# A change to a kernel

A Trainium2 kernel in raw Bass. Each change is traced through the code before it is run; then its result is given, and at the end why.

## The inputs

From the reference program:

~~~python
D_MODEL = 1024
BATCH = 1
SEQ = 1024
DEPTH = 1
BLOCK = 128
FOX_HEADS = 8
FOX_HD = 64
SWA_HEADS = 8
SWA_KV = 2
SWA_HD = 64
WINDOW = 128
POOL_WINDOWS = (2, 4, 8, 16)
POOL_GROUPS = 4
POOL_GW = 128
POOL_W = POOL_GROUPS * POOL_GW
CONV_W = 512
CONV_K = 31
N_BRANCH = 4
PEER_HEADS = 8
PEER_DQ = 256
N_KEYS = 128
N_EXPERTS = N_KEYS * N_KEYS
PEER_TOPK = 16
PEER_CHUNK = 128
LN_EPS = 1e-5
ALPHA = (2 * DEPTH) ** 0.25
BETA = (8 * DEPTH) ** -0.25
IN_SIZES = (FOX_HEADS * FOX_HD, FOX_HEADS * FOX_HD, FOX_HEADS * FOX_HD, FOX_HEADS,
            SWA_HEADS * SWA_HD, SWA_KV * SWA_HD, SWA_KV * SWA_HD,
            POOL_W, 2 * CONV_W, N_BRANCH * D_MODEL)
D_IN = 3 * FOX_HEADS * FOX_HD + FOX_HEADS + SWA_HEADS * SWA_HD + 2 * SWA_KV * SWA_HD + POOL_W + 2 * CONV_W + N_BRANCH * D_MODEL
kernel_name = "fox_pool_conv_swa_peer_deepnorm_hybrid"
_drawn_inputs = setup_inputs
def setup_inputs(seed: int = 0) -> dict:
    key = jax.random.key(seed)
    ks = jax.random.split(key, 32)
    n = lambda k, shape: jax.random.normal(k, shape, jnp.float32)
    L, D = DEPTH, D_MODEL
    return {
        "x": n(ks[0], (BATCH, SEQ, D)),
        "w_in": n(ks[1], (L, D, D_IN)) * D ** -0.5,
        "b_f": 3.0 + 0.5 * n(ks[2], (L, FOX_HEADS)),
        "swa_sinks": 0.5 * n(ks[3], (L, SWA_HEADS)),
        "pool_w": n(ks[4], (L, POOL_GROUPS, POOL_GW, POOL_GW)) * POOL_GW ** -0.5,
        "pool_scale": 1.0 + 0.1 * n(ks[5], (L, POOL_W)),
        "dw_w": n(ks[6], (L, CONV_K, CONV_W)) * CONV_K ** -0.5,
        "dw_b": 0.02 * n(ks[7], (L, CONV_W)),
        "conv_ln_g": 1.0 + 0.1 * n(ks[8], (L, CONV_W)),
        "conv_ln_b": 0.02 * n(ks[9], (L, CONV_W)),
        "p_fox": n(ks[10], (L, FOX_HEADS * FOX_HD, D)) * (FOX_HEADS * FOX_HD) ** -0.5 * BETA,
        "p_swa": n(ks[11], (L, SWA_HEADS * SWA_HD, D)) * (SWA_HEADS * SWA_HD) ** -0.5 * BETA,
        "p_pool": n(ks[12], (L, POOL_W, D)) * POOL_W ** -0.5 * BETA,
        "p_conv": n(ks[13], (L, CONV_W, D)) * CONV_W ** -0.5 * BETA,
        "w_out": n(ks[14], (L, D, D)) * D ** -0.5 * BETA,
        "ln1_g": 1.0 + 0.1 * n(ks[15], (L, D)),
        "ln1_b": 0.02 * n(ks[16], (L, D)),
        "peer_wq": n(ks[17], (L, D, PEER_HEADS * PEER_DQ)) * D ** -0.5,
        "peer_k1": n(ks[18], (L, N_KEYS, PEER_DQ // 2)) * (PEER_DQ // 2) ** -0.5,
        "peer_k2": n(ks[19], (L, N_KEYS, PEER_DQ // 2)) * (PEER_DQ // 2) ** -0.5,
        "peer_u": n(ks[20], (L, N_EXPERTS, D)) * D ** -0.5,
        "peer_v": n(ks[21], (L, N_EXPERTS, D)) * BETA,
        "ln2_g": 1.0 + 0.1 * n(ks[22], (L, D)),
        "ln2_b": 0.02 * n(ks[23], (L, D)),
    }
def setup_inputs(seed=0):
    import zlib
    import numpy as np
    out = dict(_drawn_inputs(seed))
    spreads = {}
    factors = {'swa_sinks': 3.414, 'dw_b': 3.362, 'conv_ln_b': 4.731, 'ln2_b': 2.923}
    for name, (base, spread) in spreads.items():
        noise = np.random.default_rng([zlib.crc32(name.encode()), seed]).standard_normal(out[name].shape)
        drawn = base * np.exp(spread * noise) if base else spread * noise
        out[name] = __import__('jax').numpy.asarray(drawn.astype(out[name].dtype))
    for name, factor in factors.items():
        out[name] = (out[name] * factor).astype(out[name].dtype)
    return out
~~~

## The kernel

This version passes the check below. Parts that the changes do not touch are left out, as marked.

~~~python
from contextlib import ExitStack
import concourse.bass as bass
from concourse import mybir
import numpy as np
ALU = mybir.AluOpType
ACT = mybir.ActivationFunctionType
AX = mybir.AxisListType
F32 = mybir.dt.float32
F16 = mybir.dt.float16
BF16 = mybir.dt.bfloat16
U32 = mybir.dt.uint32
P = 128
D = 1024
T = 1024
KD = D // P
NCH = T // P
H = 8
HD = 64
CK = 31
NB = 4
TOPK = 16
NKEY = 128
NSEL = H * TOPK
NEXP = NKEY * NKEY
ND = NCH // 2
DT = ND * P
NU = 2
NV = 8
DENSE_AT = [90, 96, 102, 108]
SC = 0.125
EPS = 1e-5
ALPHA = 2.0 ** 0.25
WS = 256.0
RWS = 1.0 / WS
B_T = 25
B_ALL = 30
S_PO, S_QS, S_QF, S_KF, S_KS, S_VF, S_VS = 0, 4, 8, 12, 16, 17, 21
S_CA, S_CG = S_QF, S_KF
NSLOT = 22
S_X1 = 12
S_WOF = 20
S_WO = 0
CW = 256
NQ = D // CW
def await_ge(eng, sem, value):
    eng.wait_ge(sem, value)
    if not isinstance(value, int):
        eng.nop(nofuse=True)
def mm3(pe, out, a_hi, a_lo, b_hi, b_lo, first, last):
    pe.matmul(out, a_hi, b_hi, start=first, stop=False)
    pe.matmul(out, a_hi, b_lo, start=False, stop=False)
    return pe.matmul(out, a_lo, b_hi, start=False, stop=last)
def project(nc, ctx, M, A):
    sem = lambda n: ctx.enter_context(nc.semaphore(n))
# ... lines 55 to 76 left out
    def _(sp):
        for b in range(2):
            sp.dma_start(wf[b][:], A["w_t"][b]).then_inc(w_in[b], 16)
        for i in range(4):
            sp.dma_start(xf[:, 2 * i:2 * i + 2], A["x_t"][:, 2 * i:2 * i + 2]).then_inc(x_in[i], 16)
        for dst, src in M["const_loads"]:
            sp.dma_start(dst, src).then_inc(c_in, 16)
        with sp.Fori(1, B_ALL // 2) as i:
            for s in range(2):
                sp.wait_ge(w_ready, 2 * i + (s - 1))
                sp.dma_start(wf[s][:], A["w_t"][bass.ds(2 * i + s, 1)].rearrange("o p k c -> p (o k) c")
                             ).then_inc(w_in[s], 16)
    @block.scalar
    def _(act):
        def split(b, s):
            act.wait_ge(w_in[s], b * 8 + (16 - 8 * s))
            act.activation(wh[s][:], wf[s][:], ACT.Copy, scale=WS)
            act.activation(wf[s][:], wf[s][:], ACT.Copy, scale=WS).then_inc(w_scaled, 1)
        def evacuate(b, s, slot):
            for half in range(2):
                act.wait_ge(unit_done, 2 * b + (half + 1))
                act.activation(Tt[:, bass.ds(slot, 1), half * 512:half * 512 + 512].rearrange(
                    "p o c -> p (o c)"), ps[:, 2 * s + half, :], ACT.Copy, scale=RWS).then_inc(evac, 1)
        def pool_high(g):
            act.wait_ge(pool_mm, g + 1)
            act.activation(yT_pool[:, g, :, 0, :], ps[:, 4 + 2 * (g % 2):6 + 2 * (g % 2), :].rearrange(
                "p a (b c) -> p (a b) c", b=4), ACT.Copy, scale=cv[:, 3, g:g + 1]).then_inc(pool_hi, 1)
# ... lines 104 to 162 left out
    def _(pool):
        for s in range(2):
            pool.wait_ge(w_scaled, s + 1)
            nc.gpsimd.tensor_tensor(wl[s][:], wf[s][:], wh[s][:], ALU.subtract).then_inc(w_ready, 1)
        with pool.Fori(1, B_ALL // 2) as i:
            for s in range(2):
                await_ge(pool, w_scaled, 2 * i + (s + 1))
                nc.gpsimd.tensor_tensor(wl[s][:], wf[s][:], wh[s][:], ALU.subtract).then_inc(w_ready, 1)
        pool.wait_ge(f_split, 1)
        nc.gpsimd.tensor_tensor(M["fwl"][:], M["fwf"][:], M["fwh"][:], ALU.subtract).then_inc(f_lo, 1)
# ... lines 173 to 190 left out
        def block_of(b, s, by_token, first=False):
            pe.wait_ge(w_ready, b + 1)
            for half in range(2):
                if not first:
                    pe.wait_ge(evac, 2 * b + (half - 3))
                unit(s, half, by_token, first)
        def mix_windows(g):
            pe.wait_ge(win, g + 1)
            for half in range(2):
                m = pe.matmul(ps[:, 4 + 2 * (g % 2) + half, :], M["pw"][:, g, :],
                              Tt[:, S_PO + g, 512 * half:512 * half + 512], start=True, stop=True)
            m.then_inc(pool_mm, 1)
# ... lines 203 to 240 left out
    def _(dve):
# ... lines 242 to 270 left out
        for g in range(4):
# ... lines 272 to 280 left out
            R = bufs[(g + 1) % 2]
# ... lines 282 to 309 left out
def attention(nc, ctx, M, A):
    sem = lambda n: ctx.enter_context(nc.semaphore(n))
# ... lines 312 to 315 left out
    NU = len(units)
    groups = []
    fox_groups, y_group = {}, {}
    for u in range(NU + 2):
        if u < NU:
            q = units[u][1]
            fox_groups[u] = []
            for a in range(0, q + 1, 4):
                fox_groups[u].append(len(groups))
                groups.append(("p", u, a, min(4, q + 1 - a)))
        if u >= 3 and u % 2:
            y_group[u - 2] = len(groups)
            groups.append(("y",) + units[u - 2][:2])
    sp_groups, sy_group = {}, {}
    for n in range(NCH + 1):
        if n < NCH:
            sp_groups[n] = []
            for a in range(0, 16, 4):
                sp_groups[n].append(len(groups))
                groups.append(("sp", n, a, 4))
        if n:
            sy_group[n - 1] = len(groups)
            groups.append(("sy", n - 1))
    f_abs, f_exp, f_ln, f_z, f_c = (sem(n) for n in "f_abs f_exp f_ln f_sig f_cum".split())
    cb_mm, cb_done = sem("decay_mm"), sem("decay_copied")
# ... lines 341 to 348 left out
    def group_free(eng, g):
        if g >= 2:
            eng.wait_ge(t_copied[g % 2], g // 2)
    def copied(ins, g):
        ins.then_inc(t_copied[g % 2], 1)
    def scores_bank(u):
        return 2 * (u % 2)
    @block.scalar
    def _(act):
# ... lines 358 to 392 left out
        for u in range(NU + 3):
            if u < NU:
                W = (units[u][1] + 1) * P
# ... lines 396 to 403 left out
        def swa_exps(n):
            k0 = P if n == 0 else 0
            act.wait_ge(ws_max, 2 * n + 2)
            if n >= 1:
                act.wait_ge(t_done, sp_groups[n - 1][-1] + 1)
            act.activation(M["es"][:], M["snb"][:], ACT.Exp).then_inc(ws_exp, 1)
            for h in range(H):
                act.activation(M["sp"][:, h, k0:], ps[:, h // 2, 256 * (h % 2) + k0:256 * (h % 2) + 256],
                               ACT.Exp, scale=SC, bias=M["wnb"][:, h:h + 1],
                               accum_out=M["wrs"][:, h:h + 1]).then_inc(ws_exp, 1)
# ... lines 414 to 423 left out
    def _(pe):
        def scores(u):
            j, q, r = units[u]
            b0 = scores_bank(u)
            W = (q + 1) * P
# ... lines 429 to 432 left out
            for c in range(0, W, 512):
                w = min(512, W - c)
                m = pe.matmul(ps[:, b0 + c // 512, 0:w], qs, Tt[lo:lo + HD, S_KF + j, c:c + w],
                              start=True, stop=c + w < W)
# ... lines 437 to 460 left out
        def values(u):
            j, q, r = units[u]
            for g in fox_groups[u]:
                pe.wait_ge(t_copied[g % 2], g // 2 + 1)
            if u >= 2:
                pe.wait_ge(y_done, u - 1)
            for b in range(q + 1):
                m = pe.matmul(ps[:, 6 + u % 2, 0:HD], pt[u % 2][:, b, :],
                              Tt[:, S_VF + j, b * P + r * HD:b * P + r * HD + HD], start=b == 0, stop=b == q)
            m.then_inc(pv, 1)
# ... lines 471 to 490 left out
        def swa_scores(n):
            k0 = P if n == 0 else 0
            for h in range(H):
                r, j = h // 4, h % 4
                lo = r * HD
                out = ps[:, h // 2, 256 * (h % 2) + k0:256 * (h % 2) + 256]
                pe.matmul(out, Tt[lo:lo + HD, S_QS + j, n * P:n * P + P],
                          Tt[lo:lo + HD, S_KS, (n - 1) * P + k0:(n + 1) * P], start=True, stop=False)
                m = pe.matmul(out, M["slope"][:, h, :], M["swa_mask"][:, k0:], start=False, stop=True)
            m.then_inc(ws_done, 1)
# ... lines 501 to 529 left out
    def _(dve):
# ... lines 531 to 536 left out
        dve.wait_ge(f_ln, 1)
        nc.vector.scalar_tensor_tensor(fz[:], fz[:], 0.0, ft[:], ALU.min, ALU.subtract).then_inc(f_z, 1)
        nc.vector.memset(M["ones_t"][:], 1.0).then_inc(f_z, 1)
        dve.wait_ge(f_z, 2)
# ... lines 541 to 571 left out
        def finish(u):
            j, q, r = units[u]
            dve.wait_ge(p_done, u + 1)
            nc.vector.reciprocal(rsum[:, u % 4:u % 4 + 1], rsum[:, u % 4:u % 4 + 1])
            dve.drain()
            dve.wait_ge(pv, u + 1)
            c = q * P + r * HD
            nc.vector.tensor_scalar(Tt[:, S_QF + j, c:c + HD], ps[:, 6 + u % 2, 0:HD],
                                    rsum[:, u % 4:u % 4 + 1], None, ALU.mult).then_inc(y_done, 1)
        dve.wait_ge(cb_done, 2 * H)
        for u in range(NU + 3):
            if u < NU:
                j, q, r = units[u]
                W = (q + 1) * P
# ... lines 586 to 589 left out
                nc.vector.tensor_tensor_reduce(
                    sb[u % 3][:, 0:W], ps[:, b0:b0 + 2, :].rearrange("p a b -> p (a b)")[:, 0:W],
                    cb[:, 2 * j + r, 0:W], -SC, 3e38, ALU.add, ALU.min, nb[:, u % 4:u % 4 + 1]).then_inc(s_read, 1)
            if 1 <= u <= NU:
                for g in fox_groups[u - 1]:
# ... lines 595 to 599 left out
        def swa_max(n):
            k0 = P if n == 0 else 0
            dve.wait_ge(ws_done, n + 1)
            nc.vector.tensor_reduce(M["wmx"][:], ps[:, 0:4, :].rearrange("p a (b c) -> p (a b) c", b=2)[:, :, k0:],
                                    AX.X, ALU.max)
            dve.drain()
            nc.vector.scalar_tensor_tensor(M["wnb"][:], M["wmx"][:], SC, M["sinks"][:], ALU.mult, ALU.max)
            dve.drain()
            nc.vector.tensor_tensor(M["snb"][:], M["sinks"][:], M["wnb"][:], ALU.subtract).then_inc(ws_max, 1)
            dve.drain()
            nc.vector.tensor_scalar(M["wnb"][:], M["wnb"][:], -1.0, None, ALU.mult).then_inc(ws_max, 1)
        def swa_finish(n):
            dve.wait_ge(ws_pv, n + 1)
            for r in range(2):
                ins = nc.vector.tensor_tensor(
                    Tt[:, S_QS:S_QS + 4, n * P + r * HD:n * P + r * HD + HD],
                    ps[:, 6, 256 * r:256 * r + 256].rearrange("p (a b) -> p a b", a=4),
                    M["wden"][:, 4 * r:4 * r + 4].rearrange("p (a o) -> p a o", o=1).to_broadcast([P, 4, HD]),
                    ALU.mult)
            ins.then_inc(ws_y, 1)
# ... lines 620 to 638 left out
def merge(nc, ctx, M, A):
    sem = lambda n: ctx.enter_context(nc.semaphore(n))
# ... lines 641 to 665 left out
        def split(i, s):
            act.wait_ge(s_in[s], 8 * i + (16 - 8 * s))
            act.activation(sh[s][:], sf[s][:], ACT.Copy, scale=WS)
            act.activation(sf[s][:], sf[s][:], ACT.Copy, scale=WS).then_inc(scaled, 1)
        def strips(cq, last):
            for b in range(NB):
                if b < NB - 1 or not last:
                    act.wait_ge(free, 32 * cq + (8 * b + 4))
                    split(4 * cq + (b + 1), (b + 1) % 2)
                for c in range(NCH):
                    i = 32 * cq + (8 * b + c)
                    act.wait_ge(gate_mm, i + 1)
                    act.wait_ge(free, i + 1)
                    act.activation(sg[c % 4][:], ps[:, c % 4, 0:CW], ACT.Sigmoid, scale=RWS).then_inc(gate, 1)
# ... lines 680 to 687 left out
    def _(pool):
        def low(i, s):
            await_ge(pool, scaled, 2 * i + s)
            nc.gpsimd.tensor_tensor(sl[s][:], sf[s][:], sh[s][:], ALU.subtract).then_inc(ready, 1)
        pool.wait_ge(ready, 1)
        low(0, 1)
        with pool.Fori(1, NQ * NB // 2) as i:
            for s in range(2):
                low(i, s)
# ... lines 697 to 724 left out
            for b in range(NB):
                for c in range(NCH):
                    i = 32 * cq + (8 * b + c)
                    out = Tt[:, S_X1 + c, bass.ds(cq * CW, CW)]
                    dve.wait_ge(gate, i + 1)
                    dve.wait_ge(y_mm, i + 1)
                    if b == 0:
                        nc.vector.scalar_tensor_tensor(out, ps[:, 4 + c % 4, 0:CW], RWS, sg[c % 4][:],
                                                       ALU.mult, ALU.mult).then_inc(free, 1)
                    else:
                        nc.vector.scalar_tensor_tensor(tmp[c % 2][:], ps[:, 4 + c % 4, 0:CW], RWS, sg[c % 4][:],
                                                       ALU.mult, ALU.mult).then_inc(free, 1)
                        dve.wait_ge(free, i + 5)
                        nc.vector.tensor_tensor(out, out, tmp[c % 2][:], ALU.add)
SEQ = [("m", 0), ("m", 1), ("m", 2), ("x", 0), ("m", 3), ("x", 1), ("m", 4), ("x", 2), ("m", 5), ("x", 3),
       ("m", 6), ("x", 4), ("m", 7), ("x", 5), ("x", 6), ("x", 7)]
M_STEP = {c: i for i, (kind, c) in enumerate(SEQ) if kind == "m"}
X_STEP = {c: i for i, (kind, c) in enumerate(SEQ) if kind == "x"}
GS = 4096.0
ROOT_GUESS = float(0x5F3759DF)
NROW = 2 * ND * NSEL
CHOICES = [0, 1, 3, 5, 2, 7, 4, 6]
NT = 136
WINDOW_AT = [28, 40, 52, 68]
NPRE = 80
GB = 8
NG = NEXP // P // GB
COMPUTED = [3, 5, 7, 9, 11, 13]
NPR, NVT, NHT, NUT = 20, 8, 4, 4
ROW_FUSED = 296
def block_order():
    early = iter(range(NPRE))
    late = iter(range(NPRE, NEXP // P))
    return [next(late if j // GB in COMPUTED else early) for j in range(NEXP // P)]
BLOCK = block_order()
def ring_tables():
    last = {s: -1 for s in range(5)}
    slot, use, prev, count = [], [], [], {s: 0 for s in range(7)}
    for n in range(NROW):
        if n == 64:
            last[5], last[6] = 48, 49
        s = min(last, key=lambda k: (last[k], k))
        prev.append(last[s])
        last[s] = n
        count[s] += 1
        slot.append(s)
        use.append(count[s])
    return slot, use, prev
R_SLOT, R_USE, R_PREV = ring_tables()
def pass_rows():
    cost = [41.0 if 1 <= h <= 24 else 27.4 for h in range(2 * NG)]
    total = sum(cost[:31])
    rows, at = [], 0.0
    for h in range(2 * NG + 1):
        rows.append(int(ROW_FUSED + (NROW - 2 - ROW_FUSED) * min(at / total, 1.0)))
        at += cost[min(h, 31)]
    return rows
PASS_ROW = pass_rows()
def product_rows():
    done = 12
    at = {}
    for j in range(done):
        at.setdefault(ROW_FUSED + 2 + 2 * j, []).append(j)
    for h in range(2 * NG):
        s, hf = divmod(h, 2)
        nxt = s + 1 in COMPUTED
        upto = min(GB * (s + 1) + 6 if nxt and not hf else GB * (s + 2) + (2 if not hf else 4), NEXP // P)
        a, b = PASS_ROW[h], PASS_ROW[h + 1]
        new = list(range(done, upto))
        for i, j in enumerate(new):
            at.setdefault(max(a + 6 + (b - a - 4) * i // max(len(new), 1), ROW_FUSED + 2 + 2 * j), []).append(j)
        done = max(done, upto)
    return at
PRODUCT_AT = product_rows()
PRODUCT_ROW = {j: n for n, js in PRODUCT_AT.items() for j in js}
SUM_AT = {min(PASS_ROW[h + 1] + 5, NROW + h): h for h in range(2 * NG - 1)}
def prefix_loads(j):
    return sum(1 for i in range(NHT, j + 1) if i % NHT == j % NHT and BLOCK[i] < NPRE)
H_LOAD_AT = {}
for _j in range(NHT, NEXP // P):
    if BLOCK[_j] < NPRE:
        H_LOAD_AT.setdefault(min(PRODUCT_ROW[_j - NHT] + 8, NROW - 1), []).append(_j)
GELU_HID = {g: next(h for h in range(2 * NG) if PASS_ROW[h + 1] > 256 * g + 128 or h == 2 * NG - 1)
            for g in range(1, ND)}
FOUR = {320: 4, 520: 6}
EXP_LATE = {c: next(h for h in range(2 * NG) if PASS_ROW[h + 1] > n + 62) for n, c in FOUR.items()}
def spread(first, rows, lead=0):
    n = NT - lead
    return {first + i: (lead + n * i // rows, lead + n * (i + 1) // rows) for i in range(rows)}
def choice_rows():
    at = {}
    def put(c, table):
        for n, (a, b) in table.items():
            at.setdefault(n, []).append((c, a, b))
    put(1, spread(3, 38))
    put(3, spread(44, 38))
    put(5, spread(86, 38))
    put(2, spread(128 + 34, 12))
    put(7, spread(128 + 109, 17))
    put(4, spread(320, 62))
    put(6, spread(520, 62))
    return at
CHOICE_AT = choice_rows()
ONEHOT_AT = {}
for _w, _n in enumerate((128, 128 + 46, 128 + 78, 256)):
    for _q in range(32):
        ONEHOT_AT.setdefault(_n + _q, []).append((_w, _q))
D_ROWS = {X_STEP[3]: (0, 8), X_STEP[4]: (8, 16), X_STEP[5]: (16, 24), X_STEP[6]: (24, 32), X_STEP[7]: (32, 40)}
def ffn(nc, ctx, M, A, out):
    sem = lambda n: ctx.enter_context(nc.semaphore(n))
    Tt, ps, ident = M["T"], M["ps"], M["ident"]
    big, hl, ln, stage, sco = (M[n] for n in "big hl ln stage sco".split())
    mp = big[:].bitcast(F16).rearrange("p (h k n) -> p h k n", h=2, k=KD)
    wst = big[:].rearrange("p (i t) -> p i t", t=P)
    pr = [big[:, DT * j:DT * j + DT] for j in range(NPR)]
    vt = [big[:, DT * (NPR + j):DT * (NPR + j) + DT] for j in range(NVT)]
    ht = [big[:, DT * (NPR + NVT + j):DT * (NPR + NVT + j) + DT] for j in range(NHT)]
    hp = [[hl[:, a, b, :] for b in range(2)] for a in range(2)]
    acc = [hl[:, a, :, :].rearrange("p b c -> p (b c)").bitcast(F32) for a in range(2)]
    hout = [ln[:, i // 2, DT * (i % 2):DT * (i % 2) + DT] for i in range(4)]
    sc = sco[:].rearrange("p (b n) -> p b n", n=NKEY)
    oh = sco[:].rearrange("p (e a) -> p e a", a=16)
    wo = Tt[:, S_WO:S_WO + 8, :].bitcast(F16).rearrange("p k (h c) -> p k h c", h=2)
    wof = [Tt[:, S_WOF + i, :] for i in range(2)]
    wqt = [Tt[:, 10 + i, :] for i in range(2)]
    xin = [Tt[:, 8 + i, :] for i in range(2)]
    x1t = Tt[:, 0:4, :].rearrange("p a (b t) -> p (a b) t", b=2)
    ut = [Tt[:, 4 + i, :].rearrange("p (k e) -> p k e", k=KD) for i in range(NUT)]
    o2 = Tt[:, 17, :].bitcast(F16).rearrange("p (s t n) -> p s t n", s=4, t=4)
    ah = Tt[:, 19, :].bitcast(F16).rearrange("p (s t n) -> p s t n", s=4, t=4)
    o1 = stage[:, 1024:2048].bitcast(F16).rearrange("p (s t n) -> p s t n", s=4, t=4)
    half_sum = [stage[:, DT * t:DT * t + DT] for t in range(4)]
    dense = [Tt[:, 13 + 2 * d, :] for d in range(ND)]
    again = [sco[:, 0:D], sco[:, D:2 * D]]
    ring = [Tt[:, i, :] for i in (10, 11, 20, 21)] + [M["extra"][:]] + xin
# ... lines 860 to 872 left out
    turned, t_hi, t_lo, mix, summed, normed = (sem(n) for n in "turned t_hi t_lo mix_mm summed normed".split())
    s_mm, s_out, s_stored, x1_stored = (sem(n) for n in "s_mm s_out s_stored x1_stored".split())
    sc_in, sc_free, exp_in, exp_out = (sem(n) for n in "sc_in sc_free exp_in exp_out".split())
    chosen, picked = sem("chosen"), sem("picked")
    landed = [sem(f"landed{i}") for i in range(7)]
    used = sem("rows_used")
    hid_gelu = sem("hid_gelu")
    dense_mm, dense_out = sem("dense_turned"), sem("dense_x1t")
    u_in = [sem(f"u_in{i}") for i in range(NUT)]
    h_mm, h_out = sem("h_mm"), sem("h_out")
# ... lines 883 to 893 left out
    def t_src(c):
        return x1[c]
    @block.sync
    def _(sp):
# ... lines 898 to 905 left out
        for b in range(2, 2 * H):
            sp.wait_ge(fold_mm, 2 * b - 2)
            sp.dma_start(wqt[b % 2], A["w_qt"][b]).then_inc(wq_in[b % 2], 16)
            if b < KD:
                sp.wait_ge(wo_ready, b - 1)
                sp.dma_start(wof[b % 2], A["w_o"][b]).then_inc(wo_in[b % 2], 16)
        for i, (kind, c) in enumerate(SEQ):
            if kind == "m":
                if c + 2 < NCH:
                    sp.wait_ge(summed, c + 1)
                    sp.dma_start(xin[c % 2], A["x"][P * (c + 2):P * (c + 3)]).then_inc(x_in[c % 2], 16)
                if c % 2:
                    sp.wait_ge(normed, c + 1)
                    sp.dma_start(A["x1"][c // 2], x1[c]).then_inc(x1_stored, 16)
            else:
                sp.wait_ge(s_out, 4 * c + 4)
                sp.dma_start(A["scores"][c], stage[:]).then_inc(s_stored, 16)
                if c == 0:
                    sp.wait_ge(s_stored, 16)
                    sp.dma_start(sco[:], A["scores"][0]).then_inc(sc_in, 16)
                elif c == 2:
                    sp.wait_ge(sc_free, 1)
                    sp.dma_start(sco[:], A["scores"][1]).then_inc(sc_in, 16)
        sp.wait_ge(x1_stored, 16 * ND)
        sp.wait_ge(s_stored, 16 * NCH)
        def choice_load(k):
            sp.wait_ge(sc_free, k)
            sp.dma_start(sco[:], A["scores"][CHOICES[k]]).then_inc(sc_in, 16)
        def weights_store(w):
            sp.wait_ge(w_out, 32 * w + 32)
            for a in range(4):
                sp.dma_start(A["weights"][32 * a:32 * a + 32, :, P * w:P * w + P].rearrange("b e t -> e b t"),
                             wst[:, 32 * a:32 * a + 32, :]).then_inc(w_st, 16)
        choice_load(2)
        choice_load(3)
        choice_load(4)
        weights_store(0)
        choice_load(5)
        weights_store(1)
        weights_store(2)
        choice_load(6)
        weights_store(3)
        def weights_load(j):
            if j < NEXP // P:
                sp.dma_start(pr[j % NPR], A["weights"][BLOCK[j]]).then_inc(w_in[j // 4 % (NPR // 4)], 16)
        def value_load(h, i):
            if h < 2 * NG:
                s, hf = divmod(h, 2)
                sp.dma_start(vt[i], A["v_blocks"][BLOCK[GB * s + i], :, DT * hf:DT * hf + DT]).then_inc(v_in[i // 2], 16)
        sp.wait_ge(w_st, 64 * ND)
        for j in range(4):
            weights_load(j)
            b = BLOCK[j]
            sp.wait_ge(h_st[b % 4], 16 * (b // 4 + 1))
            sp.dma_start(ht[j], A["h"][b]).then_inc(h_first, 16)
            value_load(0, j)
        for j in range(4, GB):
            weights_load(j)
            value_load(0, j)
        for j in range(GB, NPR):
            weights_load(j)
        for i in range(4):
            sp.wait_ge(h_st[i], 16 * (NPRE // 4))
        sp.dma_start(ln[:], A["ln"][:, 2:4]).then_inc(ln_in, 16)
        for h in range(2 * NG):
# ... lines 971 to 976 left out
            if h == 26:
                sp.wait_ge(sc_free, NCH)
                for d in range(2):
                    sp.dma_start(again[d], A["x1"][d]).then_inc(again_in, 16)
        for d in range(ND):
            sp.wait_ge(dense_done, d + 1)
            c = 2 * d + 1
            sp.dma_start(out[P * c:P * c + P, :], dense[d]).then_inc(stored, 16)
            if d < 2:
                sp.dma_start(again[d], A["x1"][d + 2]).then_inc(again_in, 16)
        sp.wait_ge(stored, 16 * ND)
        sp.wait_ge(sparse_stored, 16 * ND)
        sp.wait_ge(again_in, 16 * ND)
    @block.gpsimd
    def _(pool):
        def finished(g):
            c = 2 * g
            pool.wait_ge(sparse_done, g + 1)
            pool.dma_start(out[P * c:P * c + P, :], x1[c]).then_inc(sparse_stored, 16)
        for n in range(NROW):
# ... lines 997 to 1012 left out
            for j in H_LOAD_AT.get(n, ()):
                b = BLOCK[j]
                pool.wait_ge(p_done, j - NHT + 1)
                pool.dma_start(ht[j % NHT], A["h"][b]).then_inc(h_in[j % NHT], 16)
        finished(ND - 1)
    @block.tensor
    def _(pe):
        def turn(i):
            kind, c = SEQ[i]
            if i:
                pe.wait_ge(t_lo, i)
            if kind == "x":
                pe.wait_ge(normed, c + 1)
            for k in range(KD):
                m = pe.transpose(ps[:, k // 4, P * (k % 4):P * (k % 4) + P], x1[c][:, P * k:P * k + P], ident[:])
            m.then_inc(turned, 1)
        def fold(b):
            pe.wait_ge(wq_in[b % 2], 16 * (b // 2 + 1))
            for a in range(2):
                u = 2 * b + a
                if u >= 4:
                    pe.wait_ge(fold_lo, u - 3)
                for j in range(4):
                    k = 4 * a + j
                    m = pe.matmul(ps[:, 4 + u % 4, P * j:P * j + P], wqt[b % 2][:, P * k:P * k + P], kt[:, b % 2, :],
                                  start=True, stop=True)
                m.then_inc(fold_mm, 1)
# ... lines 1040 to 1052 left out
        def scored(i, c):
            pe.wait_ge(t_lo, i + 1)
            for q in range(4):
                u = 4 * c + q
                if u >= 2:
                    pe.wait_ge(s_out, u - 1)
                for k in range(KD):
                    tok = slice(P * k, P * k + P)
                    col = slice(512 * q, 512 * q + 512)
                    m = mm3(pe, ps[:, 6 + u % 2, :], hp[i % 2][0][:, tok], hp[i % 2][1][:, tok], mp[:, 0, k, col],
                            mp[:, 1, k, col], k == 0, k == KD - 1)
                m.then_inc(s_mm, 1)
# ... lines 1065 to 1068 left out
        pe.wait_ge(fold_lo, 4 * KD)
        for i, (kind, c) in enumerate(SEQ):
            if i + 1 < len(SEQ):
                turn(i + 1)
            (mixed if kind == "m" else scored)(i, c)
        for d in range(ND):
            if d >= 2:
                pe.wait_ge(dense_out, d - 1)
            for k in range(KD):
                m = pe.transpose(ps[:, 2 + 2 * (d % 2) + k // 4, P * (k % 4):P * (k % 4) + P],
                                 x1[2 * d + 1][:, P * k:P * k + P], ident[:])
            m.then_inc(dense_mm, 1)
        pe.wait_ge(dense_out, ND)
        pe.wait_ge(s_out, 4 * NCH)
        def table_block(u):
            pe.wait_ge(u_in[u % NUT], 16 * (u // NUT + 1))
            if u >= 4:
                pe.wait_ge(h_out, u - 3)
            bank = (4 if u < NPRE else 0) + u % 4
            for k in range(KD):
                m = pe.matmul(ps[:, bank, :], ut[u % NUT][:, k, :], x1t[:, k, :], start=k == 0, stop=k == KD - 1)
            m.then_inc(h_mm, 1)
        def turn_picks(w):
            pe.wait_ge(picked, w + 1)
            if w:
                pe.wait_ge(tri_out, w)
            for f in range(3):
                m = pe.transpose(ps[:, 0, P * f:P * f + P], pick[:, w % 2, f, :], ident[:])
            m.then_inc(tri_mm, 1)
        def weight_group(w, q):
            n = 32 * w + q
            pe.wait_ge(a_done, n + 1)
            if n >= 3:
                pe.wait_ge(w_out, n - 2)
            for t in range(4):
                dst = ps[:, 1 + n % 3, P * t:P * t + P]
                pe.matmul(dst, o2[:, n % 4, t, :], ah[:, n % 4, t, :], start=True, stop=False)
                m = pe.matmul(dst, o2[:, n % 4, t, :], o1[:, n % 4, t, :], start=False, stop=True)
            m.then_inc(w_mm, 1)
        for u in range(NPRE):
            for w, at in enumerate(WINDOW_AT):
                if u == at - 1:
                    turn_picks(w)
                if at <= u < at + 8:
                    for q in range(4 * (u - at), 4 * (u - at) + 4):
                        weight_group(w, q)
            table_block(u)
        pe.wait_ge(w_out, 32 * ND)
        pe.wait_ge(tri_out, ND)
        pe.wait_ge(h_out, NPRE)
        for h in range(2 * NG):
            s, hf = divmod(h, 2)
            if h:
                pe.wait_ge(v_out, 4 * h)
            for i in range(GB):
                j = GB * s + i
                pe.wait_ge(v_in[i // 2], 32 * h + 32)
                pe.wait_ge(p_done, j + 1)
                for t in range(ND):
                    m = pe.matmul(ps[:, 4 + t, :], pr[j % NPR][:, P * t:P * t + P], vt[i], start=i == 0,
                                  stop=i == GB - 1)
                m.then_inc(v_mm, 1)
            if 1 <= h <= 24:
                for u in range(NPRE + 2 * h - 2, NPRE + 2 * h):
                    table_block(u)
    @block.scalar
    def _(act):
        def high(i):
            act.wait_ge(turned, i + 1)
            if i >= 2:
                kind, c = SEQ[i - 2]
                act.wait_ge(*((mix, c + 1) if kind == "m" else (s_mm, 4 * c + 4)))
            act.activation(hp[i % 2][0], ps[:, 0:2, :].rearrange("p a b -> p (a b)"), ACT.Copy).then_inc(t_hi, 1)
        def exps(k):
            act.wait_ge(exp_in, k + 1)
            act.activation(gx[:], gx[:], ACT.Exp).then_inc(exp_out, 1)
        high(0)
        for b in range(2 * H):
# ... lines 1147 to 1152 left out
            if b < KD:
                if b >= 2:
                    act.wait_ge(wo_in[b % 2], 16 * (b // 2))
                act.activation(wo[:, b, 0, :], wof[b % 2], ACT.Copy, scale=WS).then_inc(wo_high, 1)
        for i, (kind, c) in enumerate(SEQ):
            if i + 1 < len(SEQ):
                high(i + 1)
            if kind == "x":
                for q in range(4):
                    act.wait_ge(s_mm, 4 * c + q + 1)
                    if c and q == 0:
                        act.wait_ge(s_stored, 16 * c)
                    act.activation(stage[:, 512 * q:512 * q + 512], ps[:, 6 + q % 2, :], ACT.Copy, scale=RWS
                                   ).then_inc(s_out, 1)
            if i == X_STEP[2]:
                exps(0)
        for i in range(NUT):
            act.dma_start(ut[i], A["u_t"][i]).then_inc(u_in[i], 16)
        for d in range(ND):
            act.wait_ge(dense_mm, d + 1)
            act.activation(x1t[:, :, P * d:P * d + P],
                           ps[:, 2 + 2 * (d % 2):4 + 2 * (d % 2), :].rearrange("p a (k c) -> p (a k) c", c=P), ACT.Copy
                           ).then_inc(dense_out, 1)
        def pick_copies(w):
            act.wait_ge(tri_mm, w + 1)
            if w:
                act.wait_ge(w_mm, 32 * w)
                act.wait_ge(o_done, 32 * w)
            act.activation(pt[:, 0:2, :].rearrange("p a b -> p (a b)"), ps[:, 0, 0:2 * P], ACT.Copy).then_inc(tri_hi, 1)
            act.activation(gh16[:], ps[:, 0, 2 * P:3 * P], ACT.Copy, scale=GS)
            act.activation(pt[:, 2, :], ps[:, 0, 2 * P:3 * P], ACT.Copy, scale=GS).then_inc(tri_hi, 1)
            act.wait_ge(tri_hi, 2 * w + 2)
            act.activation(pt[:, 3, :], gh16[:], ACT.Copy).then_inc(tri_out, 1)
            act.wait_ge(tri_lo, w + 1)
            act.wait_ge(tri_out, w + 1)
        def gated(w, q):
            n = 32 * w + q
            act.wait_ge(o_done, n + 1)
            if n >= 4:
                act.wait_ge(w_mm, n - 3)
            for t in range(4):
                tok = slice(4 * q + t, 4 * q + t + 1)
                act.activation(ah[:, n % 4, t, :], o1[:, n % 4, t, :], ACT.Copy, scale=pt[:, 3, tok])
                ins = act.activation(o1[:, n % 4, t, :], o1[:, n % 4, t, :], ACT.Copy, scale=pt[:, 2, tok])
            ins.then_inc(a_done, 1)
        def weights_out(w, q):
            n = 32 * w + q
            act.wait_ge(w_mm, n + 1)
            if q == 0 and w:
                act.wait_ge(w_st, 64 * w)
            act.activation(wst[:, :, 4 * q:4 * q + 4], ps[:, 1 + n % 3, :].rearrange("p (t i) -> p i t", t=4),
                           ACT.Copy, scale=1.0 / GS).then_inc(w_out, 1)
        def hid_out(g):
            act.wait_ge(used, 2 * NSEL * g + NSEL)
            act.activation(hid[:, g % 2, :], hid[:, g % 2, :], ACT.Gelu).then_inc(hid_gelu, 1)
        def next_table(u):
            if u + NUT < NEXP // P:
                act.dma_start(ut[u % NUT], A["u_t"][u + NUT]).then_inc(u_in[u % NUT], 16)
        for u in range(NPRE):
            for w, at in enumerate(WINDOW_AT):
                if u == at - 1:
                    if w == 1:
                        exps(4)
                    if w == 3:
                        exps(5)
                    pick_copies(w)
                    for q in range(4):
                        gated(w, q)
                if at <= u < at + 8:
                    for q in range(4 * (u - at), 4 * (u - at) + 4):
                        weights_out(w, q)
                    for q in range(4 * (u - at) + 4, min(4 * (u - at) + 8, 32)):
                        gated(w, q)
            act.wait_ge(h_mm, u + 1)
            if u >= 4:
                act.wait_ge(h_st[u % 4], 16 * (u // 4))
            act.activation(hout[u % 4], ps[:, 4 + u % 4, :], ACT.Gelu).then_inc(h_out, 1)
            next_table(u)
            act.wait_ge(h_out, u + 1)
            act.dma_start(A["h"][u], hout[u % 4]).then_inc(h_st[u % 4], 16)
            if u == 2:
                exps(1)
            if u == 14:
                exps(2)
            if u == 25:
                exps(3)
            if u == 26:
                hid_out(0)
        for h in range(2 * NG):
            for c, at in EXP_LATE.items():
                if at == h:
                    exps(CHOICES.index(c))
            for g, at in GELU_HID.items():
                if at == h:
                    hid_out(g)
            act.wait_ge(v_mm, GB * h + GB)
            if h:
                act.wait_ge(added, h)
            for t in range(ND):
                act.activation(half_sum[t], ps[:, 4 + t, :], ACT.Copy).then_inc(v_out, 1)
            if 1 <= h <= 24:
                for u in range(NPRE + 2 * h - 2, NPRE + 2 * h):
                    j = GB * COMPUTED[(u - NPRE) // GB] + (u - NPRE) % GB
                    act.wait_ge(h_mm, u + 1)
                    act.wait_ge(p_done, j - NHT + 1)
                    act.activation(ht[j % NHT], ps[:, u % 4, :], ACT.Gelu).then_inc(h_out, 1)
                    next_table(u)
    @block.vector
    def _(dve):
        st, mv, rs = M["st"], M["mv"], M["rstd"]
        def layer_norm(row):
            gain, shift = ln[:, 0, :], ln[:, 1, :]
# ... lines 1265 to 1283 left out
        def low(i):
            dve.wait_ge(t_hi, i + 1)
            nc.vector.tensor_tensor(hp[i % 2][1], ps[:, 0:2, :].rearrange("p a b -> p (a b)"), hp[i % 2][0],
                                    ALU.subtract).then_inc(t_lo, 1)
        def first_norm(c):
            dve.wait_ge(x_in[c % 2], 16 * (c // 2 + 1))
            nc.vector.tensor_scalar(xin[c % 2], xin[c % 2], ALPHA, None, ALU.mult)
            dve.drain()
            dve.wait_ge(mix, c + 1)
            nc.vector.scalar_tensor_tensor(x1[c], ps[:, 2 + 2 * (c % 2):4 + 2 * (c % 2), :].rearrange("p a b -> p (a b)"),
                                           RWS, xin[c % 2], ALU.mult, ALU.add).then_inc(summed, 1)
            dve.drain()
            layer_norm(x1[c]).then_inc(normed, 1)
# ... lines 1297 to 1396 left out
            elif k == 133:
                ka, kb = keys_of[:, 0, :], keys_of[:, 1, :]
                if c % 2:
                    d = c // 2
                    if d >= 2:
                        dve.wait_ge(tri_mm, d - 1)
                    nc.vector.tensor_copy(pick[:, d % 2, 0:2, :], keys_of)
                else:
                    nc.vector.scalar_tensor_tensor(idx[:, c // 2, :], ka, float(NKEY), kb, ALU.mult, ALU.add)
                dve.wait_ge(exp_out, o + 1)
                nc.vector.tensor_reduce(gsum[:], gx[:].rearrange("p (h k) -> p h k", h=H), AX.X, ALU.add)
                dve.drain()
            elif k == 134:
                nc.vector.reciprocal(gsum[:], gsum[:])
                dve.drain()
            elif k == 135:
                dst = pick[:, (c // 2) % 2, 2, :] if c % 2 else gg[:, (c // 2) % 2, :]
                nc.vector.tensor_tensor(dst.rearrange("p (h k) -> p h k", h=H), gx[:].rearrange("p (h k) -> p h k", h=H),
                                        gsum[:].rearrange("p (h o) -> p h o", o=1).to_broadcast([P, H, TOPK]),
                                        ALU.mult).then_inc(picked if c % 2 else chosen, 1)
                dve.drain()
        def onehots(w, q):
            n = 32 * w + q
            if q == 0:
                dve.wait_ge(tri_hi, 2 * w + 2)
                nc.vector.tensor_tensor(pt[:, 2, :], pt[:, 2, :], gh16[:], ALU.subtract).then_inc(tri_lo, 1)
            if n >= 4:
                dve.wait_ge(w_mm, n - 3)
            keys = iota[:].rearrange("p (o n) -> p o n", o=1).to_broadcast([P, 4, NKEY])
            for f, dst in ((1, o2), (0, o1)):
                ins = nc.vector.tensor_tensor(
                    dst[:, n % 4, :, :],
                    pt[:, f, 4 * q:4 * q + 4].rearrange("p (t o) -> p t o", o=1).to_broadcast([P, 4, NKEY]), keys,
                    ALU.is_equal)
            ins.then_inc(o_done, 1)
        def product(j):
            dve.wait_ge(w_in[j // 4 % (NPR // 4)], 64 * (j // NPR + 1))
            if j < NHT:
                dve.wait_ge(h_first, 16 * NHT)
            elif BLOCK[j] < NPRE:
                dve.wait_ge(h_in[j % NHT], 16 * prefix_loads(j))
            else:
                dve.wait_ge(h_out, BLOCK[j] + 1)
            nc.vector.tensor_tensor(pr[j % NPR], pr[j % NPR], ht[j % NHT], ALU.mult).then_inc(p_done, 1)
        def add_half(h):
            s, hf = divmod(h, 2)
            for t in range(ND):
                dst = dense[t][:, DT * hf:DT * hf + DT]
                dve.wait_ge(v_out, 4 * h + t + 1)
                if s == 0:
                    ins = nc.vector.tensor_copy(dst, half_sum[t])
                else:
                    ins = nc.vector.tensor_tensor(dst, dst, half_sum[t], ALU.add)
            ins.then_inc(added, 1)
        def second_norm(g):
            if g == 0:
                dve.wait_ge(ln_in, 48)
            layer_norm(x1[2 * g]).then_inc(sparse_done, 1)
        def row(n):
            g, r = divmod(n, 2 * NSEL)
            e = r % NSEL
            for c, a, b in CHOICE_AT.get(n, ()):
                for k in range(a, b):
                    choose(c, k)
            for w, q in ONEHOT_AT.get(n, ()):
                onehots(w, q)
            for j in PRODUCT_AT.get(n, ()):
# ... lines 1464 to 1493 left out
        for b in range(2 * H):
# ... lines 1495 to 1500 left out
            if b < KD:
                dve.wait_ge(wo_high, b + 1)
                nc.vector.scalar_tensor_tensor(wo[:, b, 1, :], wof[b % 2], WS, wo[:, b, 0, :], ALU.mult,
                                               ALU.subtract).then_inc(wo_ready, 1)
        for i, (kind, c) in enumerate(SEQ):
            if i + 1 < len(SEQ):
                low(i + 1)
# ... lines 1508 to 1526 left out
        dve.drain()
        for d in range(ND):
            dve.wait_ge(again_in, 16 * (2 if d < 2 else 4))
            nc.vector.scalar_tensor_tensor(dense[d], again[d % 2], ALPHA, dense[d], ALU.mult, ALU.add)
            dve.drain()
            layer_norm(dense[d]).then_inc(dense_done, 1)
def build_mix(nc, ctx, A, out):
    keep = lambda n, s, d: ctx.enter_context(nc.sbuf_tensor(n, s, d))
    M = {}
    M["T"] = keep("tiles", [P, NSLOT, T], F32)
    M["ps"] = ctx.enter_context(nc.psum_tensor("ps", [P, 8, 512], F32))
# ... lines 1538 to 1540 left out
    def pair_view(ap):
        return ap.bitcast(F16).rearrange("p j (q h c) -> p j q h c", q=NCH, h=2)
# ... lines 1543 to 1545 left out
    A = dict(A)
    for n, shape in (("weights", (NEXP // P, P, DT)), ("h", (NPRE, P, DT)), ("scores", (NCH, P, 2 * H * NKEY)),
                     ("x1", (ND, P, D))):
        A[n] = nc.dram_tensor(n + "_kept", shape, F32, kind="Internal").ap()
    A["v_blocks"] = A["v"].rearrange("(b e) c -> b e c", e=P)
    with ExitStack() as early:
        sb = lambda n, s, d: early.enter_context(nc.sbuf_tensor(n, s, d))
# ... lines 1553 to 1560 left out
        with ExitStack() as c1:
            s1 = lambda n, s, d: c1.enter_context(nc.sbuf_tensor(n, s, d))
# ... lines 1563 to 1584 left out
        with ExitStack() as c2:
            s2 = lambda n, s, d: c2.enter_context(nc.sbuf_tensor(n, s, d))
# ... lines 1587 to 1602 left out
        with ExitStack() as c3:
            s3 = lambda n, s, d: c3.enter_context(nc.sbuf_tensor(n, s, d))
# ... lines 1605 to 1610 left out
    with ExitStack() as late:
        sb = lambda n, s, d: late.enter_context(nc.sbuf_tensor(n, s, d))
        for n, name, shape, dt in (
                ("kt", "keys_t", [P, 2, NKEY], F32), ("iota", "iota_sb", [P, NKEY], F32),
                ("st", "bn_st", [P, 2, 6], F32), ("mv", "bn_mv", [P, 2], F32), ("rstd", "rstd", [P, 3], F32),
                ("idx_all", "expert_ids", [P, ND, NSEL], U32), ("gg_all", "gates", [P, 2, NSEL], F32),
                ("hid_all", "hidden_sums", [P, 2, NSEL], F32), ("pick", "picks", [P, 2, 3, NSEL], F32),
                ("pick_t", "picks_t", [P, 4, P], F32), ("gh16", "gate_hi", [P, P], F16),
# ... lines 1619 to 1629 left out
def layout(x, w_in, b_f, swa_sinks, pool_w, pool_scale, dw_w, dw_b, conv_ln_g, conv_ln_b,
# ... lines 1631 to 1635 left out
    names = "qf kf vf f qs ks vs po ca cg gl".split()
    at = dict(zip(names, zip(np.cumsum([0] + sizes[:-1]), sizes)))
    cols = {n: w[:, a:a + s] for n, (a, s) in at.items()}
    swa = np.concatenate([np.r_[j * HD:(j + 1) * HD, (4 + j) * HD:(5 + j) * HD] for j in range(4)])
    cols["qs"] = cols["qs"][:, swa]
    wt = np.concatenate([cols[n] for n in "ca cg po qs qf kf ks vf vs".split()], 1)
    assert wt.shape[1] == B_ALL * P
    def kblocks(m, width):
        k = m.shape[0] // P
        return m.reshape(k, P, -1, width).transpose(2, 1, 0, 3)
    def rows(v):
        return np.broadcast_to(np.asarray(v)[0][None, :], (P, np.asarray(v).shape[1]))
    def chans(v):
        return np.asarray(v)[0].reshape(-1, P).T
# ... lines 1650 to 1652 left out
    strips = np.stack([np.concatenate([kblocks(gl[:, b], CW), kblocks(ps_[n], CW)], 2)
                       for b, n in enumerate(["fox", "pool", "conv", "swa"])], 1)
    i, j = np.arange(P)[:, None], np.arange(2 * P)[None, :]
    dist = i + P - j
# ... lines 1657 to 1684 left out
def kernel(**inputs):
    import concourse.bacc as bacc
    from concourse.bass_utils import run_bass_kernel_spmd
    nc = bacc.Bacc("TRN2", target_bir_lowering=False, num_devices=1)
    arrays = layout(**inputs)
    A = {n: nc.dram_tensor(n, a.shape, mybir.dt.from_np(a.dtype), kind="ExternalInput").ap()
         for n, a in arrays.items()}
    out = nc.dram_tensor("out", (T, D), F32, kind="ExternalOutput").ap()
    with ExitStack() as ctx:
        build_mix(nc, ctx, A, out)
    r = run_bass_kernel_spmd(nc, [arrays], core_ids=[0])
    return r.results[0]["out"].reshape(1, T, D)
~~~

## The check

Each version is built for the chip and then run in the instruction-level simulator with its race detector on. The run must end, and the outputs must be finite and agree with the reference within bounds. A version can fail by a data race, a semaphore race, a deadlock, NaN or inf, wrong values, a read of memory that it has not written, or a refusal by the build. The simulator fills memory that was never written with NaN and refuses most reads of bytes that still belong to an earlier tile.

## Change 1, to the kernel above

~~~diff
--- before.py
+++ after.py
@@ -745,13 +745,13 @@
 NROW = 2 * ND * NSEL
 CHOICES = [0, 1, 3, 5, 2, 7, 4, 6]
 NT = 136
-WINDOW_AT = [28, 40, 52, 68]
+WINDOW_AT = [4, 24, 44, 64]
 NPRE = 80
 GB = 8
 NG = NEXP // P // GB
 COMPUTED = [3, 5, 7, 9, 11, 13]
 NPR, NVT, NHT, NUT = 20, 8, 4, 4
-ROW_FUSED = 296
+ROW_FUSED = 322
 def block_order():
     early = iter(range(NPRE))
     late = iter(range(NPRE, NEXP // P))
@@ -818,17 +818,17 @@
             at.setdefault(n, []).append((c, a, b))
     put(1, spread(3, 38))
     put(3, spread(44, 38))
-    put(5, spread(86, 38))
-    put(2, spread(128 + 34, 12))
-    put(7, spread(128 + 109, 17))
+    put(5, spread(114, 38))
+    put(2, spread(184, 24))
+    put(7, spread(210, 36))
     put(4, spread(320, 62))
     put(6, spread(520, 62))
     return at
 CHOICE_AT = choice_rows()
 ONEHOT_AT = {}
-for _w, _n in enumerate((128, 128 + 46, 128 + 78, 256)):
+for _w, _n in enumerate((42, 112, 182, 252)):
     for _q in range(32):
-        ONEHOT_AT.setdefault(_n + _q, []).append((_w, _q))
+        ONEHOT_AT.setdefault(_n + 2 * _q, []).append((_w, _q))
 D_ROWS = {X_STEP[3]: (0, 8), X_STEP[4]: (8, 16), X_STEP[5]: (16, 24), X_STEP[6]: (24, 32), X_STEP[7]: (32, 40)}
 def ffn(nc, ctx, M, A, out):
     sem = lambda n: ctx.enter_context(nc.semaphore(n))
@@ -1109,8 +1109,8 @@
             for w, at in enumerate(WINDOW_AT):
                 if u == at - 1:
                     turn_picks(w)
-                if at <= u < at + 8:
-                    for q in range(4 * (u - at), 4 * (u - at) + 4):
+                if at <= u < at + 16:
+                    for q in range(2 * (u - at), 2 * (u - at) + 2):
                         weight_group(w, q)
             table_block(u)
         pe.wait_ge(w_out, 32 * ND)
@@ -1211,17 +1211,13 @@
         for u in range(NPRE):
             for w, at in enumerate(WINDOW_AT):
                 if u == at - 1:
-                    if w == 1:
-                        exps(4)
-                    if w == 3:
-                        exps(5)
                     pick_copies(w)
-                    for q in range(4):
+                    for q in range(2):
                         gated(w, q)
-                if at <= u < at + 8:
-                    for q in range(4 * (u - at), 4 * (u - at) + 4):
+                if at <= u < at + 16:
+                    for q in range(2 * (u - at), 2 * (u - at) + 2):
                         weights_out(w, q)
-                    for q in range(4 * (u - at) + 4, min(4 * (u - at) + 8, 32)):
+                    for q in range(2 * (u - at) + 2, min(2 * (u - at) + 4, 32)):
                         gated(w, q)
             act.wait_ge(h_mm, u + 1)
             if u >= 4:
@@ -1232,12 +1228,16 @@
             act.dma_start(A["h"][u], hout[u % 4]).then_inc(h_st[u % 4], 16)
             if u == 2:
                 exps(1)
-            if u == 14:
+            if u == 12:
                 exps(2)
-            if u == 25:
-                exps(3)
             if u == 26:
                 hid_out(0)
+            if u == 31:
+                exps(3)
+            if u == 48:
+                exps(4)
+            if u == 57:
+                exps(5)
         for h in range(2 * NG):
             for c, at in EXP_LATE.items():
                 if at == h:
~~~

### Trace

1. The diff, in order:
   - `WINDOW_AT` becomes [4, 24, 44, 64]. These are the table blocks at which PE and ACT serve the four weight windows (`ps` banks 0 to 3, `o1`, `o2`, `ah`, `wst`).
   - `ROW_FUSED` goes 296 to 322 and moves `PASS_ROW`, `PRODUCT_AT`, `SUM_AT`, `H_LOAD_AT`, `GELU_HID` and `EXP_LATE`.
   - `choice_rows`: chunk 5 moves to rows 114..151, chunk 2 to 184..207, chunk 7 to 210..245.
   - `ONEHOT_AT`: windows start at rows 42, 112, 182 and 252, one `onehots` every second row.
   - PE: 16 blocks per window, two `weight_group` each.
   - ACT: two `gated` as lead, then two `weights_out` and two `gated` per block.
   - ACT: `exps(2)` at u 12, `exps(3)` at 31, `exps(4)` at 48, `exps(5)` at 57.
   - The SP block is untouched.

2. Coverage. For at=4, u=4..19 gives q = 0,1 up to 30,31 on PE. ACT issues `gated` 0,1 at u=3, then 2,3 at u=4, up to 30,31 at u=18; at u=19 `range(32, 32)` is empty. All 32 groups appear once. The last window ends at u=79, inside `NPRE` = 80. Windows do not overlap: 19<23, 39<43, 59<63.

3. Are picks ready before their one-hots? Window w uses chunk 2w+1. Chunk 1 ends at row 40 (window at 42), chunk 3 at 81 (112), chunk 5 at 151 (182), chunk 7 at 245 (252). `pick` slot reuse waits `tri_mm, d - 1`: chunk 5 needs 1 and chunk 7 needs 2, both transposed earlier. This is ordered.

4. Can `exps(2)` at u=12 hang with window 0? Before it, ACT runs `gated(0, 18)` and `gated(0, 19)`, needing `o_done` 20, that is row 42+38=80. Row 80's one-hot waits `w_mm` 16, given by PE's group 15 at u=11, whose `gated` ran at ACT u=10. Chunk 3's last row 81 holds k=132..135; k=133 waits `exp_out`. The exp request therefore comes by row 81 at the latest, and the next one-hot is at row 82. The order is narrow but works.

5. `hid_out(0)` at u=26 waits `used` 128. Before it ACT needs `gated(1, 7)`, row 126. Row 128 holds the next one-hot, so row 127 can finish, provided window 1 flows freely. That proviso depends on every ACT wait at the start of window 1.

6. Window 1's start on ACT. At u=24 `weights_out(1, 0)` runs `if q == 0 and w: act.wait_ge(w_st, 64 * w)`, so `w_st` must be 64. Only `weights_store(0)` on SP supplies those four increments of 16. The SP program order is `choice_load(2)`, `choice_load(3)`, `choice_load(4)`, `weights_store(0)`, `choice_load(5)`, `weights_store(1)`. `choice_load(4)` waits `sc_free` 4, the release of `sco` by the fourth choice, `CHOICES[3]` = chunk 5.

7. Where was that before? Chunk 5 ran in rows 86..123 and window 1's one-hots began at 174, so SP passed `choice_load(4)` long before. Now chunk 5 occupies rows 114..151, inside window 1's rows 112..174. How far can DVE go while ACT stands at u=24?
   - ACT has issued `gated` for n=32,33 at u=23, so `a_done` is 34. At u=24 `weights_out(1, 0)` precedes `gated(1, 2)`, so `a_done` stays 34.
   - PE runs groups n=32,33 at u=24: `w_out` needs 30 and 31, and 32 is present. `w_mm` reaches 34. PE's next group, n=34, needs `a_done` 35.
   - DVE's `onehots` for n waits `w_mm, n - 3`. n=36 needs 33, n=37 needs 34; both pass (rows 120, 122). n=38 (q=6) needs 35, at row 124. DVE stops in row 124.

8. How much of chunk 5 is done there? `row` runs the choices before the one-hots. `spread(114, 38)` gives row 124 (i=10) the steps 136*10//38=35 up to 136*11//38=39. Steps 0..38 of 136 are complete.

9. Could `sc_free` reach 4 by step 38? The increment is in the omitted part of `choose`, so its exact step is not printed. What is printed: `sco` holds 2H=16 score lists per token (`sc`), from each of which a top 16 must be taken, and the same bytes are viewed as one-hot scratch `oh` with 16 columns per selected entry. `keys_of` is consumed only at k=133. If `oh` serves that key lookup, the release cannot come before it, near the end of the 136 steps. Even a release right after the 16 score lists would have to fit in 39 steps, barely more than two per list, with the remaining 97 left for the pair stage. A release that early is improbable.

10. The cycle, then: ACT u=24 waits `w_st` 64; SP waits `sc_free` 4 ahead of `weights_store(0)`; DVE must go past row 124 to release `sco` but waits `w_mm` 35; PE waits `a_done` 35 for n=34; ACT gives that only after `weights_out(1, 0)`. The Trainium skill, under debugging hangs, names an unsatisfiable set of semaphore waits as the usual origin of such a stop. Each of these queues meets its waits in program order, so no schedule avoids it.

11. Window 2 has the same shape. ACT at u=44 waits `w_st` 128 from `weights_store(1)`, which stands behind `choice_load(5)` and `sc_free` 5, chunk 2's release in rows 184..207. DVE would stop at q=6, row 194, with steps up to 136*11//24=62 done. Avoiding both stops needs release by step 38 in one and step 61 in the other; the first is stricter. Window 3 needs `weights_store(2)`, which directly follows `weights_store(1)`, so it is free of this.

12. Remaining places, briefly. `exps(4)` at u=48: row 206's one-hot, n=76, needs `w_mm` 73, given by PE at u=48; the exp request is in row 207 at the latest, so this closes. `exps(3)` at u=31: row 150, n=51, needs `w_mm` 48, given at u=31, before row 151. Chunk 2 is chosen by row 207, before its rows begin at 256. Products start at row 324, after the last one-hot at 252+62=314. No new aliasing appears: banks 1 to 3 keep the `w_out, n - 2` wait and the one-hot slots keep `w_mm, n - 3`.

13. Weighing. Buffers stay guarded, so races and wrong values are unlikely. The fault met first is the stop at window 1, in which SP's fixed order puts `choice_load(4)` before the store ACT needs. Its one unseen premise is the step at which `sc_free` rises. The forecast is a deadlock.

Verdict before the run: it deadlocks (chance of passing: 9 in 100).

### Result

The version failed with a data race.

~~~text
RaceCondition: Single-core race (core 0)
WRITE(score_out) without proper synchronization with prior op READ(score_out) that updates s_stored to 128, but this WRITE only waited on s_stored >= 112. The prior op is SDMA packets on HWDGE queue of SP (qSPDynamicHW) engines 0,1,2,3,4,5,6,7,8,9,10,11,12,13,14,15 (#111 on engine 0).
Prior Instruction I-8320 :  SP DMACopy wait:S[s_out]>=32 out=[dt.float32@scores_kept_set+1835008:[[2048, 128], [1, 2048]]] in=[dt.float32@score_out_set:[[2048, 128], [1, 2048]]] queue=qSPDynamicHW mode=Copy oob_is_err=True cce_op=AluOpType.bypass single_packet=False ant_dge_precooked=True  update:S[s_stored]+=16
Current Instruction I-21733 : DVE TensorTensor out=[dt.float16@score_out_set+2048:[[4096, 128], [1, 512]]] in=[dt.float32@picks_t_set:[[512, 128], [1, 4], [0, 128]], dt.float32@iota_sb_set:[[128, 128], [0, 4], [1, 128]]] op=AluOpType.is_equal  update:S[onehots]++1
~~~

## Trying a fix

The race is new. DVE's I-21733 writes `o1`, which is `stage[:, 1024:2048]` as fp16, slot n%4 = 0. SP's I-8320 still reads all of `stage` for `A["scores"][7]`. The 112 is the wait shown for the write, likely inherited from ACT's `16 * c` at c = 7. Only SP waits for 128, before `choice_load(2)`, and DVE would learn it through chunk 3's `sc_in`, at row 44. The change put `onehots(0, 0)` at row 42; formerly it was row 128. The repair must give group 0 the count 128, so DVE waits on `s_stored` there and later groups inherit it. Steps 6, 7, 10 and 11 hold a second fault: both `choice_load` calls stand before stores that ACT needs. Storing first breaks both cycles.

~~~diff
--- before.py
+++ after.py
@@ -939,8 +939,8 @@
         choice_load(2)
         choice_load(3)
+        weights_store(0)
         choice_load(4)
-        weights_store(0)
+        weights_store(1)
         choice_load(5)
-        weights_store(1)
         weights_store(2)
         choice_load(6)
@@ -1418,4 +1418,6 @@
         def onehots(w, q):
             n = 32 * w + q
+            if n == 0:
+                dve.wait_ge(s_stored, 16 * NCH)
             if q == 0:
                 dve.wait_ge(tri_hi, 2 * w + 2)
~~~

All eight score stores finish before group 0 writes `o1`, and none depends on that write. `weights_store(0)` needs row 104, then `choice_load(4)` needs chunk 5 by row 151. `weights_store(1)` needs row 174, ahead of chunk 2's load use at 184; `choice_load(5)` follows chunk 2 by row 207, ahead of 210. Counts keep their values. The remaining risk is an ordering in omitted `choose` or row code that the early stop hid, so passing is likely but not certain. Chance of passing: 82 in 100.

The patched version passed the check.

The run confirms that no race remains at group 0 and that the schedule ends; it was not run on a chip. The added wait cures the race without giving up any part of the change. The reorder has no run of its own, so the second deadlock stays unproven. "DVE would learn it through chunk 3's `sc_in`, at row 44" rests on left-out lines of `choose`.

## Why change 1 failed

The deciding rule is the one the Trainium skill gives on DMA: only the full semaphore count shows that a DMA is done. Seven finished stores say nothing of the eighth, and the count that starts a store does not end it.

Before the change, chunks 3 and 5 were chosen ahead of window 0's one-hots. Their loads follow SP's wait for all the score stores, so DVE was likely ordered by its wait on those loads, in unprinted `choose`. Chunks 0 and 1 are loaded before that wait and give no such order.

On a chip, an unfinished store would save one-hots as chunk 7's scores. The hazard is real, though whether it strikes depends on timing (not run).

The trace in hindsight. Step 12 went wrong: "No new aliasing appears". It compared PSUM banks and the four one-hot slots only. The alias itself is old; what is new is the time of the write, and step 12 did not ask what else used `o1`'s bytes at row 42. Step 13's "Buffers stay guarded" rested on this, and its "The fault met first is the stop at window 1" is false: the race is met at window 0.

Step 3 checked that the picks were ready and their slots free, not that the bytes the one-hots are written to were free.

The deadlock of steps 6 to 11 was not reached: the race stopped the version first. The counts of steps 7 and 8 hold, but step 9 guesses the release point and step 10 then claims certainty. The patched version lacks that cycle wherever `sc_free` rises, because `weights_store(0)` now precedes `choice_load(4)` and `weights_store(1)` precedes `choice_load(5)`. Its pass does not show that the cycle was real.

To carry over. When a write is moved earlier in a schedule, list every view of its bytes and every DMA or engine instruction that may still be using them. Then find what puts the end of each such use before the write at its new place, directly or through another engine's waits; for a DMA this is usually a wait on its full count.
